# A change to a kernel

A Trainium2 kernel in Tile. Each change is traced through the code before it is run; then its result is given, and at the end why.

## The inputs

From the reference program:

~~~python
D_MODEL = 1024
BATCH = 1
SEQ = 1024
DEPTH = 1
GLA_HEADS = 4
GLA_DK = 64
GLA_DV = 128
GLA_KEY = GLA_HEADS * GLA_DK
GLA_VAL = GLA_HEADS * GLA_DV
GLA_RANK = 16
GLA_TAU = 16.0
GLA_CHUNK = 64
SGU_HEADS = 4
SGU_CHUNK = 128
SGU_W = 512
SGU_DH = SGU_W // SGU_HEADS
CONV_GROUPS = 4
CONV_W = 512
CONV_K = 3
N_BRANCH = 3
D_FF = 2816
FFN_CONV_K = 3
EPS = 1e-6
IN_SPLITS = (GLA_KEY, GLA_KEY, GLA_VAL, GLA_VAL, GLA_RANK, SGU_W, SGU_W, CONV_W, CONV_W, CONV_W, N_BRANCH * D_MODEL)
IN_COLS = 2 * GLA_KEY + 2 * GLA_VAL + GLA_RANK + 2 * SGU_W + 3 * CONV_W + N_BRANCH * D_MODEL
kernel_name = 'hybrid_gla_sgu_shortconv_convffn'
_first_inputs = setup_inputs
_narrow_inputs = setup_inputs
~~~

The reference program's inputs, by name, type and shape:

~~~text
x: float32 [1, 1024, 1024]
norm_mix: float32 [1, 1024]
w_in: float32 [1, 1024, 7184]
gla_w_alpha: float32 [1, 16, 256]
gla_b_alpha: float32 [1, 256]
gla_norm: float32 [1, 512]
gla_w_out: float32 [1, 512, 1024]
sgu_ln_g: float32 [1, 512]
sgu_ln_b: float32 [1, 512]
sgu_ws: float32 [1, 4, 128, 128]
sgu_bs: float32 [1, 4, 128]
sgu_w_out: float32 [1, 512, 1024]
conv_w: float32 [1, 3, 512]
conv_w_out: float32 [1, 512, 1024]
w_o: float32 [1, 1024, 1024]
norm_ffn: float32 [1, 1024]
ffn_w_up: float32 [1, 1024, 5632]
ffn_conv_w: float32 [1, 3, 5632]
ffn_conv_b: float32 [1, 5632]
ffn_w_down: float32 [1, 2816, 1024]
norm_final: float32 [1024]
~~~

## The kernel

This version passes the check below.

~~~python
from contextlib import ExitStack
import numpy as np
import concourse.bass as bass
import concourse.tile as tile
from concourse import mybir
from concourse._compat import with_exitstack
from concourse.masks import make_identity
F32 = mybir.dt.float32
F32R = mybir.dt.float32r
I32 = mybir.dt.int32
AF = mybir.ActivationFunctionType
ALU = mybir.AluOpType
P = 128
T = 1024
D = 1024
NK = D // P
NT = T // P
HALF = 512
D_FF = 2816
NF = D_FF // P
EPS = 1e-6
GROUPS = (6, 6, 6, 4)
C_Q, C_K, C_V, C_GO, C_AL, C_SU, C_SV, C_CB, C_CC, C_CX, C_GT = (
    0, 256, 512, 1024, 1536, 1552, 2064, 2576, 3088, 3600, 4112)
V_NM, V_NF, V_BA, V_GN, V_CW, V_FW, V_FB, V_N = 0, 8, 16, 18, 22, 34, 166, 210
def plan():
    names = ["wv0", "wv1", "wv2", "wv3"]
    names += ["cc0", "cx0", "cb0", "q0", "k0", "cc1", "cx1", "cb1", "q1", "k1",
              "cc2", "cx2", "cb2", "cc3", "cx3", "cb3"]
    def merge(b):
        r = []
        for dt in range(NK):
            r.append(f"gt{b}{dt}")
            if dt % 2 == 0:
                r.append(f"y{b}{dt}")
        return r
    names += merge(2) + [f"go{h}" for h in range(4)] + merge(0)
    names += ["sv0", "sv1", "sv2", "sv3"] + [f"su{h}" for h in range(4)] + merge(1)
    names += [f"wo{dt}" for dt in range(NK)]
    f0 = 0
    ups = []
    for gi, g in enumerate(GROUPS):
        ups.append([(f"fg{f}", f"fu{f}") for f in range(f0, f0 + g)])
        f0 += g
    for gi, g in enumerate(GROUPS):
        for f, pair in enumerate(ups[gi]):
            if gi == 0 or f > 0:
                names += list(pair)
        if gi + 1 < len(GROUPS):
            names += list(ups[gi + 1][0])
            names += [f"dn{gi}{dt}" for dt in range(NK)]
        else:
            names += [f"dr{f}" for f in range(f0 - g, f0)]
    return names
def width(name):
    if name.startswith("wv"):
        return 2 * 528
    if name.startswith("dn"):
        return GROUPS[int(name[2])] * P
    return 1024
def host_layout(inp):
    w_in = inp["w_in"][0]
    w_up = inp["ffn_w_up"][0]
    w_dn = inp["ffn_w_down"][0]
    outs = (inp["gla_w_out"][0], inp["sgu_w_out"][0], inp["conv_w_out"][0])
    cols = {"q": C_Q, "k": C_K, "go": C_GO, "su": C_SU, "cb": C_CB, "cc": C_CC, "cx": C_CX}
    def kt(w):
        n, c = w.shape
        return w.reshape(n // P, P, c).transpose(1, 0, 2).reshape(-1)
    starts = np.cumsum((0,) + GROUPS)
    parts = []
    for name in plan():
        if name[:2] == "wv":
            r = slice(256 * int(name[2]), 256 * int(name[2]) + 256)
            parts.append(kt(np.concatenate([w_in[r, C_AL:C_AL + 16], w_in[r, C_V:C_V + 512]], axis=1)))
        elif name[:2] == "sv":
            r = slice(256 * int(name[2]), 256 * int(name[2]) + 256)
            parts.append(kt(w_in[r, C_SV:C_SV + 512]))
        elif name[:2] == "gt":
            c = C_GT + int(name[2]) * D + int(name[3]) * P
            parts.append(kt(w_in[:, c:c + P]))
        elif name[:2] == "wo":
            c = int(name[2]) * P
            parts.append(kt(inp["w_o"][0][:, c:c + P]))
        elif name[:2] in ("fg", "fu"):
            c = int(name[2:]) * P + (D_FF if name[1] == "u" else 0)
            parts.append(kt(w_up[:, c:c + P]))
        elif name[:2] == "dn":
            g, c = int(name[2]), int(name[3]) * P
            parts.append(kt(w_dn[starts[g] * P:starts[g + 1] * P, c:c + P]))
        elif name[:2] == "dr":
            f = int(name[2:])
            parts.append(w_dn[f * P:f * P + P].reshape(-1))
        elif name[0] == "y":
            w = outs[int(name[1])]
            c = int(name[2]) * P
            parts.append(np.stack([w[:, c:c + P], w[:, c + P:c + 2 * P]])
                         .reshape(2, 4, P, P).transpose(2, 0, 1, 3).reshape(-1))
        else:
            h = int(name[-1])
            c = cols[name[:-1]] + h * P
            parts.append(kt(w_in[:, c:c + P]))
    wst = np.concatenate(parts)
    def pv(v):
        return v.reshape(-1, P).T
    fw, cw = inp["ffn_conv_w"][0], inp["conv_w"][0]
    vec = np.concatenate(
        [pv(inp["norm_mix"][0]), pv(inp["norm_ffn"][0]), pv(inp["gla_b_alpha"][0]), pv(inp["gla_norm"][0])]
        + [pv(cw[i]) for i in range(3)] + [pv(fw[i]) for i in range(3)] + [pv(inp["ffn_conv_b"][0])], axis=1)
    xt = inp["x"][0].reshape(NT, P, NK, P).transpose(0, 3, 2, 1)
    wst_t = inp["sgu_ws"][0].transpose(2, 0, 1)
    rows = np.concatenate([inp["sgu_ln_g"][0], inp["sgu_ln_b"][0], inp["sgu_bs"][0].reshape(-1), inp["norm_final"]])
    arr = {"wst": wst, "vec": vec, "xt": xt, "x": inp["x"][0], "ws": wst_t, "wal": inp["gla_w_alpha"][0], "rows": rows}
    return {k: np.ascontiguousarray(v) for k, v in arr.items()}
@with_exitstack
def trunk_kernel(ctx: ExitStack, tc: tile.TileContext, wst, vec, xt, x, ws, wal, rows, out):
    nc = tc.nc
    const = ctx.enter_context(tc.tile_pool(name="const", bufs=1))
    sm = ctx.enter_context(tc.tile_pool(name="sm", bufs=2))
    hpool = ctx.enter_context(tc.tile_pool(name="hpool", bufs=1))
    wpool = ctx.enter_context(tc.tile_pool(name="wpool", bufs=3))
    bpool = ctx.enter_context(tc.tile_pool(name="bpool", bufs=25))
    big = ctx.enter_context(tc.tile_pool(name="big", bufs=3, space=bass.MemoryType.PSUM))
    sml = ctx.enter_context(tc.tile_pool(name="sml", bufs=2, space=bass.MemoryType.PSUM))
    ctx.enter_context(tc.manual_schedule(engines={mybir.EngineType.SP}))
    def B(shape=(P, T), dt=F32, name="b"):
        return bpool.tile(list(shape), dt, name=name, tag="b")
    def PS():
        return big.tile([P, T], F32, name="ps", tag="ps")
    def PSS():
        return sml.tile([P, HALF], F32, name="pss", tag="pss")
    def f(ap):
        return ap.bitcast(F32)
    def mm(o, l, r, start, stop):
        nc.tensor.matmul(o, lhsT=l, rhs=r, start=start, stop=stop)
    names = plan()
    offs = {}
    o = 0
    for n in names:
        offs[n] = o
        o += P * width(n)
    shapes = {}
    ready = {}
    pos = [0]
    def prep_next():
        if pos[0] >= len(names):
            return
        n = names[pos[0]]
        pos[0] += 1
        w = width(n)
        raw = B((P, w), name="wbr") if n[:2] == "wv" else wpool.tile([P, w], F32, name="raw", tag="raw", bufs=2)
        nc.sync.dma_start(out=raw, in_=wst[offs[n]:offs[n] + P * w].rearrange("(p n) -> p n", p=P))
        if n[:2] in ("wv", "sv", "dr"):
            hi, lo = B((P, w), F32R, "wbh"), B((P, w), F32R, "wbl")
        else:
            hi = wpool.tile([P, w], F32R, name="whi", tag="whi")
            lo = wpool.tile([P, w], F32R, name="wlo", tag="wlo")
        nc.scalar.copy(hi, raw)
        eng = nc.vector if n in ("wv0", "wv2") else nc.gpsimd
        eng.tensor_tensor(lo, raw, f(hi), op=ALU.subtract)
        ready[n] = (hi, lo)
    def weights(n, ahead=2):
        i = names.index(n)
        while pos[0] < min(len(names), i + 1 + ahead):
            prep_next()
        return ready.pop(n)
    def kview(w, c=P):
        return tuple(t.rearrange("p (k c) -> p k c", c=c) for t in w)
    def dense(ps, w, mh, ml, halves=(0, 1), k0=0):
        hi, lo = w
        n = hi.shape[1]
        for k in range(n):
            for hf in halves:
                s = slice(hf * HALF, hf * HALF + HALF)
                mm(ps[:, s], hi[:, k], mh(k0 + k)[:, s], k == 0, False)
                mm(ps[:, s], hi[:, k], ml(k0 + k)[:, s], False, False)
                mm(ps[:, s], lo[:, k], mh(k0 + k)[:, s], False, k == n - 1)
    def split(t, eng=None):
        hi, lo = B(dt=F32R, name="hi"), B(dt=F32R, name="lo")
        nc.scalar.copy(hi, t)
        (eng or nc.vector).tensor_tensor(lo, t, f(hi), op=ALU.subtract)
        return hi, lo
    vecs = const.tile([P, V_N], F32, name="vecs")
    nc.sync.dma_start(out=vecs, in_=vec)
    eps = const.tile([P, 1], F32, name="eps")
    nc.vector.memset(eps, EPS)
    warm = const.tile([P, 1], F32, name="warm")
    nc.scalar.activation(warm, eps, AF.Sqrt)
    xps, xrows = [], []
    def load_x(c):
        xp = wpool.tile([P, NK, P], F32, name="xp", tag="wlo" if c % 2 else "whi")
        if c == 0:
            nc.sync.dma_start(out=xp[:, 0:4], in_=xt[c, :, 0:4])
            nc.sync.dma_start(out=xp[:, 4:8], in_=xt[c, :, 4:8])
        else:
            nc.sync.dma_start(out=xp, in_=xt[c])
        xps.append(xp)
    def load_rows(c):
        xr = wpool.tile([P, D], F32, name="xr", tag="raw", bufs=2)
        nc.sync.dma_start(out=xr, in_=x[c * P:c * P + P])
        xrows.append(xr)
    load_x(0)
    ident = const.tile([P, P], F32, name="ident")
    make_identity(nc, ident)
    ones = const.tile([P, P], F32, name="ones")
    nc.vector.memset(ones, 1.0)
    walpha = const.tile([16, 256], F32, name="walpha")
    mask = const.tile([P, P], F32, name="mask")
    nc.gpsimd.memset(mask, 1.0)
    nc.gpsimd.affine_select(mask, mask, pattern=[[1, P]], compare_op=ALU.is_ge, fill=0.0, base=0,
                            channel_multiplier=-1)
    nc.gpsimd.memset(mask[0:64, 64:128], 0.0)
    dec = const.tile([P, 2, 16], F32, name="dec")
    def col(i):
        return vecs[:, i:i + 1]
    h_hi = hpool.tile([P, NK, T], F32R, name="h_hi")
    h_lo = hpool.tile([P, NK, T], F32R, name="h_lo")
    rst = const.tile([P, NT], F32, name="rst")
    xhl = {}
    def scale_piece(c):
        xp = xps[c]
        eng = nc.vector if c < 2 else nc.gpsimd
        hi, lo = B((P, NK, P), F32R, "xgh"), B((P, NK, P), F32R, "xgl")
        parts = (slice(0, 4), slice(4, 8)) if c == 0 else (slice(0, 8),)
        for ks in parts:
            n = ks.stop - ks.start
            g = vecs[:, V_NM + ks.start:V_NM + ks.stop].unsqueeze(2).broadcast_to([P, n, P])
            eng.tensor_tensor(xp[:, ks], xp[:, ks], g, op=ALU.mult)
            nc.scalar.copy(hi[:, ks], xp[:, ks])
        for ks in parts:
            nc.vector.tensor_tensor(lo[:, ks], xp[:, ks], f(hi)[:, ks], op=ALU.subtract)
        xhl[c] = (xp, hi, lo)
    def rstd_of(rs, ps, n):
        nc.scalar.activation(rs, ps, AF.Sqrt, scale=1.0 / n, bias=eps)
        nc.vector.reciprocal(rs, rs)
    def spread(ps, j, r):
        mm(ps[:, j * P:j * P + P], r.broadcast_to([P, P]), ident, True, True)
    def rstd_piece(c):
        rs = rst[:, c:c + 1]
        nc.scalar.activation(xrows[c], xrows[c], AF.Square, accum_out=rs)
        rstd_of(rs, rs, D)
    def norm_piece(c):
        xg = xhl[c][0]
        cs = slice(c * P, c * P + P)
        ps = PSS()
        spread(ps, 0, rst[:, c:c + 1])
        nc.vector.tensor_tensor(xg, xg, ps[:, :P].unsqueeze(1).broadcast_to([P, NK, P]), op=ALU.mult)
        nc.scalar.copy(h_hi[:, :, cs], xg)
        nc.vector.tensor_tensor(h_lo[:, :, cs], xg, f(h_hi)[:, :, cs], op=ALU.subtract)
    def hh(k):
        return h_hi[:, k]
    def hl(k):
        return h_lo[:, k]
    vas = [B((P, 2, 528), name="va") for _ in range(4)]
    ET = mybir.EngineType
    ps = PSS()
    for _ in range(20):
        mm(ps[:, :P], ones, ones, True, True)
    with tc.manual_schedule(engines={ET.PE, ET.Activation, ET.DVE, ET.Pool}):
        scale_piece(0)
        wv = [kview(weights(f"wv{i}", 0), 528) for i in range(4)]
        load_rows(0)
        for c in range(1, NT):
            load_x(c)
            load_rows(c)
        nc.sync.dma_start(out=walpha, in_=wal)
        for c in range(NT):
            if c + 1 < NT:
                scale_piece(c + 1)
            rstd_piece(c)
            _, xh, xl = xhl[c]
            ps = PS()
            for i, (q, part) in enumerate(((0, 0), (1, 0), (0, 1), (2, 0), (1, 1), (3, 0), (2, 1), (3, 1))):
                w = wv[q][part]
                for k in (2 * q, 2 * q + 1):
                    for o0, i0, n in ((0, 0, 272), (HALF, 272, 256)):
                        r = w[:, k % 2, i0:i0 + n]
                        mm(ps[:, o0:o0 + n], xh[:, k], r, i == 0 and k == 0, i == 7 and k == 7)
                        if part == 0:
                            mm(ps[:, o0:o0 + n], xl[:, k], r, False, False)
            va = vas[c // 2]
            rs = rst[:, c:c + 1]
            nc.scalar.activation(va[:, c % 2, 0:272], ps[:, 0:272], AF.Copy, scale=rs)
            nc.scalar.activation(va[:, c % 2, 272:528], ps[:, HALF:HALF + 256], AF.Copy, scale=rs)
            if c == 1:
                norm_piece(0)
            if c > 0:
                norm_piece(c)
            if c == NT - 1:
                prep_next()
                prep_next()
    decays = {}
    def decay(p):
        ps = PS()
        for hf in range(2):
            s = slice(hf * HALF, hf * HALF + HALF)
            mm(ps[:, s], walpha[:, p * P:p * P + P], alrt[0:16, s], True, True)
        t1, t2 = B(name="t1"), B(name="t2")
        ba = col(V_BA + p)
        nc.scalar.activation(t2, ps, AF.Abs, bias=ba)
        nc.vector.tensor_scalar(t1, ps, ba, 0.0, op0=ALU.add, op1=ALU.min)
        nc.scalar.activation(t2, t2, AF.Exp, scale=-1.0)
        nc.scalar.activation(t2, t2, AF.Ln, bias=ones[:, 0:1])
        nc.vector.tensor_tensor(t1, t1, t2, op=ALU.subtract)
        reset = B(name="reset")
        nc.gpsimd.memset(reset, 1.0)
        nc.gpsimd.memset(reset.rearrange("p (n c) -> p n c", c=64)[:, :, 0:1], 0.0)
        b = B(name="cum")
        nc.vector.tensor_tensor_scan(b, reset, t1, 0.0, op0=ALU.mult, op1=ALU.add)
        b3 = b.rearrange("p (n c) -> p n c", c=64)
        ee = B(name="ee")
        nc.gpsimd.tensor_tensor(ee.rearrange("p (n c) -> p n c", c=64),
                                b3[:, :, 63:64].broadcast_to([P, 16, 64]), b3, op=ALU.subtract)
        nc.scalar.activation(dec[:, p], b3[:, :, 63], AF.Exp, scale=1.0 / 16.0)
        e1, e2 = B(name="e1"), B(name="e2")
        nc.scalar.activation(e1, b, AF.Exp, scale=1.0 / 16.0)
        nc.scalar.activation(e2, b, AF.Exp, scale=-1.0 / 16.0)
        nc.scalar.activation(ee, ee, AF.Exp, scale=1.0 / 16.0)
        decays[p] = (e1, e2, ee)
    qk = {}
    def qk_pair(p):
        e1, e2, ee = decays[p]
        w = kview(weights(f"q{p}"))
        ps = PS()
        dense(ps, w, hh, hl)
        nc.vector.scalar_tensor_tensor(e1, ps, 0.125, e1, op0=ALU.mult, op1=ALU.mult)
        w = kview(weights(f"k{p}"))
        ps = PS()
        dense(ps, w, hh, hl)
        nc.vector.tensor_tensor(e2, ps, e2, op=ALU.mult)
        nc.vector.tensor_tensor(ee, ps, ee, op=ALU.mult)
        qk[p] = (e1, e2, ee)
    ots = [None] * 4
    carry = {}
    def gla_unit(p, hf):
        q_t, k_t, k_e = qk[p]
        tk = [slice((hf * 4 + j) * P, (hf * 4 + j) * P + P) for j in range(4)]
        ps = PSS()
        for j in range(4):
            nc.tensor.transpose(out=ps[:, j * P:j * P + P], in_=k_e[:, tk[j]], identity=ident)
        kp = B((P, 4, P), name="kp")
        nc.scalar.copy(kp, ps.rearrange("p (j c) -> p j c", c=P))
        cps = [PSS(), PSS()]
        for j in range(4):
            c = hf * 4 + j
            va = vas[c // 2]
            for r in range(2):
                if c == 7 and r == 1:
                    continue
                rs = slice(r * 64, r * 64 + 64)
                for e in range(2):
                    h = p * 2 + e
                    mm(cps[r][e * 64:e * 64 + 64, j * P:j * P + P], kp[rs, j, e * 64:e * 64 + 64],
                       va[rs, c % 2, 16 + h * P:16 + h * P + P], True, True)
        st = carry.get(p)
        if st is None:
            st = B((P, 8, P), name="st")
        nx = B((P, 8, P), name="st") if hf == 0 else None
        for n in range(8):
            g = hf * 8 + n
            if g == 15:
                continue
            cs_ = cps[n % 2][:, (n // 2) * P:(n // 2) * P + P]
            dst = st[:, n + 1] if n < 7 else nx[:, 0]
            if g == 0:
                nc.vector.tensor_copy(dst, cs_)
            else:
                nc.vector.scalar_tensor_tensor(dst, st[:, n], dec[:, p, g:g + 1], cs_, op0=ALU.mult, op1=ALU.add)
        carry[p] = nx
        sps = [PSS(), PSS()]
        for j in range(4):
            for e in range(2):
                es = slice(e * 64, e * 64 + 64)
                mm(sps[e][:, j * P:j * P + P], k_t[es, tk[j]], q_t[es, tk[j]], True, True)
        scs = []
        for e in range(2):
            sc = B((P, 4, P), name="sc")
            nc.gpsimd.memset(sc, 0.0)
            nc.vector.copy_predicated(sc, mask.bitcast(I32).unsqueeze(1).broadcast_to([P, 4, P]),
                                      sps[e].rearrange("p (j c) -> p j c", c=P))
            scs.append(sc)
        for e in range(2):
            h = p * 2 + e
            es = slice(e * 64, e * 64 + 64)
            ps = PSS()
            for j in range(4):
                c = hf * 4 + j
                va = vas[c // 2]
                mm(ps[:, j * P:j * P + P], va[:, c % 2, 16 + h * P:16 + h * P + P], scs[e][:, j], True, False)
                for r in range(2):
                    if c == 0 and r == 0:
                        continue
                    n = 2 * j + r
                    mm(ps[:, n * 64:n * 64 + 64], st[es, n], q_t[es, c * P + r * 64:c * P + r * 64 + 64],
                       False, r == 1)
            if ots[h] is None:
                ots[h] = B(name="ot")
            nc.scalar.copy(ots[h][:, hf * HALF:hf * HALF + HALF], ps)
    yc = []
    cv = {}
    def conv_c(c):
        ps = PS()
        w = kview(weights(f"cc{c}"))
        dense(ps, w, hh, hl, halves=(0,))
        dense(ps, w, hh, hl, halves=(1,))
        cv[c] = B(name="cct")
        nc.scalar.copy(cv[c], ps)
    def conv_x(c):
        ps = PS()
        dense(ps, kview(weights(f"cx{c}")), hh, hl)
        z = B((P, T + 2), name="z")
        nc.gpsimd.memset(z[:, 0:2], 0.0)
        nc.vector.tensor_tensor(z[:, 2:T + 2], ps, cv[c], op=ALU.mult)
        y = B(name="y")
        nc.scalar.activation(y, z[:, 2:T + 2], AF.Identity, scale=col(V_CW + 8 + c))
        nc.vector.scalar_tensor_tensor(y, z[:, 1:T + 1], col(V_CW + 4 + c), y, op0=ALU.mult, op1=ALU.add)
        nc.vector.scalar_tensor_tensor(y, z[:, 0:T], col(V_CW + c), y, op0=ALU.mult, op1=ALU.add)
        cv[c] = y
    def conv_b(c):
        y = cv.pop(c)
        ps = PS()
        dense(ps, kview(weights(f"cb{c}")), hh, hl)
        nc.vector.tensor_tensor(y, ps, y, op=ALU.mult)
        yc.append(split(y))
    def conv(c):
        conv_c(c)
        conv_x(c)
        conv_b(c)
    conv_c(0)
    conv_x(0)
    alrt = B(name="alrt")
    for hf in range(2):
        ps = PSS()
        for j in range(4):
            c = hf * 4 + j
            nc.tensor.transpose(out=ps[0:16, j * P:j * P + P], in_=vas[c // 2][:, c % 2, 0:16], identity=ident)
        nc.scalar.copy(alrt[0:16, hf * HALF:hf * HALF + HALF], ps[0:16])
    decay(0)
    conv_b(0)
    qk_pair(0)
    gla_unit(0, 0)
    conv(1)
    gla_unit(0, 1)
    decay(1)
    qk_pair(1)
    gla_unit(1, 0)
    conv(2)
    gla_unit(1, 1)
    conv(3)
    ones_r = const.tile([P, P], F32R, name="ones_r")
    nc.vector.tensor_copy(ones_r, ones)
    def head_norm(h):
        sq = B(name="osq")
        nc.scalar.activation(sq, ots[h], AF.Square)
        hi, lo = split(sq)
        for hf in range(2):
            s = slice(hf * HALF, hf * HALF + HALF)
            ps = PSS()
            mm(ps, ones_r, hi[:, s], True, False)
            mm(ps, ones_r, lo[:, s], False, True)
            nc.scalar.activation(sq[:, s], ps, AF.Sqrt, scale=1.0 / P, bias=eps)
        nc.vector.reciprocal(sq, sq)
        nc.vector.scalar_tensor_tensor(ots[h], ots[h], col(V_GN + h), sq, op0=ALU.mult, op1=ALU.mult)
    for h in range(4):
        head_norm(h)
    merged = [None] * NK
    mhl = [None] * NK
    def merge(b, act):
        wy = None
        for dt in range(NK):
            ps = PS()
            dense(ps, kview(weights(f"gt{b}{dt}")), hh, hl)
            sg = B(name="sg")
            nc.scalar.activation(sg, ps, AF.Sigmoid)
            if dt % 2 == 0:
                wy = kview(weights(f"y{b}{dt}"))
            ps = PS()
            w = tuple(t[:, (dt % 2) * 4:(dt % 2) * 4 + 4] for t in wy)
            dense(ps, w, lambda k: act[k][0], lambda k: act[k][1])
            if b == 2:
                nc.vector.tensor_tensor(sg, ps, sg, op=ALU.mult)
                merged[dt] = sg
                continue
            nc.vector.tensor_tensor(sg, ps, sg, op=ALU.mult)
            m = merged[dt]
            if b == 0:
                nc.gpsimd.tensor_tensor(m, m, sg, op=ALU.add)
            else:
                nc.vector.tensor_tensor(m, m, sg, op=ALU.add)
                mhl[dt] = split(m)
    merge(2, yc)
    ya = []
    for h in range(4):
        ps = PS()
        dense(ps, kview(weights(f"go{h}")), hh, hl)
        sg = B(name="sgo")
        nc.scalar.activation(sg, ps, AF.Sigmoid)
        nc.vector.tensor_tensor(sg, ps, sg, op=ALU.mult)
        nc.vector.tensor_tensor(sg, sg, ots[h], op=ALU.mult)
        ya.append(split(sg))
    merge(0, ya)
    wsv = [kview(weights(f"sv{i}", 0), 512) for i in range(4)]
    lngb = B((P, 2, 512), name="lngb")
    nc.sync.dma_start(out=lngb.rearrange("p a c -> p (a c)"), in_=rows[0:1024].partition_broadcast(P))
    bst = B((P, 8, P), name="bst")
    nc.sync.dma_start(out=bst[:, 0:4].rearrange("p a c -> p (a c)"), in_=rows[1024:1536].partition_broadcast(P))
    nc.sync.dma_start(out=bst[:, 4:8], in_=ws)
    wsm = bst[:, 4:8]
    nc.gpsimd.affine_select(wsm, wsm, pattern=[[0, 4], [1, P]], compare_op=ALU.is_ge, fill=0.0, base=0,
                            channel_multiplier=-1)
    mvs = const.tile([P, NT, 2], F32, name="mvs")
    vns = [B((P, 2, 512), name="vn") for _ in range(4)]
    for c in range(NT):
        cs = slice(c * P, c * P + P)
        ps = PSS()
        for k in range(NK):
            hi, lo = wsv[k // 2]
            mm(ps, h_hi[:, k, cs], hi[:, k % 2], k == 0, False)
            mm(ps, h_hi[:, k, cs], lo[:, k % 2], False, False)
            mm(ps, h_lo[:, k, cs], hi[:, k % 2], False, k == NK - 1)
        vn = vns[c // 2][:, c % 2]
        nc.scalar.activation(vn, ps, AF.Gelu_apprx_tanh)
        st6 = sm.tile([P, 6], F32, name="st6")
        nc.vector.bn_stats(st6, vn)
        nc.vector.bn_aggr(mvs[:, c], st6)
    us = []
    for h in range(4):
        ps = PS()
        dense(ps, kview(weights(f"su{h}")), hh, hl)
        u = B(name="u")
        nc.scalar.activation(u, ps, AF.Gelu_apprx_tanh)
        us.append(u)
        if h == 0:
            rstd = const.tile([P, NT], F32, name="rstd")
            nc.scalar.activation(rstd, mvs[:, :, 1], AF.Sqrt, bias=eps)
            nc.vector.reciprocal(rstd, rstd)
            for c in range(NT):
                vn = vns[c // 2][:, c % 2]
                nc.vector.tensor_scalar(vn, vn, mvs[:, c, 0:1], rstd[:, c:c + 1], op0=ALU.subtract, op1=ALU.mult)
                nc.gpsimd.tensor_tensor(vn, vn, lngb[:, 0], op=ALU.mult)
                nc.gpsimd.tensor_tensor(vn, vn, lngb[:, 1], op=ALU.add)
    yb = []
    for h in range(4):
        ps = PS()
        for c in range(NT):
            mm(ps[:, c * P:c * P + P], vns[c // 2][:, c % 2, h * P:h * P + P], wsm[:, h], True, True)
        t = B(name="mx")
        nc.vector.tensor_tensor(t.rearrange("p (c t) -> p c t", t=P), ps.rearrange("p (c t) -> p c t", t=P),
                                bst[:, h].unsqueeze(1).broadcast_to([P, NT, P]), op=ALU.add)
        nc.vector.tensor_tensor(t, t, us[h], op=ALU.mult)
        yb.append(split(t))
    merge(1, yb)
    x2 = [None] * NK
    acc = B(name="acc")
    sums = [None, None]
    def wo_tile(dt, w, ps, halves):
        for hf in halves:
            dense(ps, w, lambda k: mhl[k][0], lambda k: mhl[k][1], halves=(hf,))
            s = slice(hf * HALF, hf * HALF + HALF)
            nc.vector.tensor_tensor(x2[dt][:, s], ps[:, s], x2[dt][:, s], op=ALU.add)
            if dt == 0:
                nc.scalar.activation(acc[:, s], x2[dt][:, s], AF.Square)
                continue
            sq = B((P, HALF), name="xsq")
            nc.scalar.activation(sq, x2[dt][:, s], AF.Square)
            eng = nc.gpsimd if dt < NK - 1 else nc.vector
            eng.tensor_tensor(acc[:, s], acc[:, s], sq, op=ALU.add)
            if dt == NK - 1:
                sums[hf] = PSS()
                for j in range(4):
                    mm(sums[hf][:, j * P:j * P + P], acc[:, hf * HALF + j * P:hf * HALF + j * P + P], ones, True, True)
    def load_x2(dt):
        x2[dt] = B(name="x2")
        nc.sync.dma_start(out=x2[dt].rearrange("p (c t) -> p c t", t=P), in_=xt[:, :, dt].rearrange("c p t -> p c t"))
    for dt in range(6):
        load_x2(dt)
        wo_tile(dt, kview(weights(f"wo{dt}")), PS(), (0, 1))
    load_x2(6)
    load_x2(7)
    w6, w7 = kview(weights("wo6")), kview(weights("wo7"))
    h_hi = hpool.tile([P, NK, T], F32R, name="h_hi")
    h_lo = hpool.tile([P, NK, T], F32R, name="h_lo")
    rst2 = const.tile([P, NT], F32, name="rst2")
    def norm_half(hf):
        s = slice(hf * HALF, hf * HALF + HALF)
        rs = rst2[:, hf * 4:hf * 4 + 4]
        rstd_of(rs, sums[hf].rearrange("p (j c) -> p j c", c=P)[:, :, 0], D)
        ps = PSS()
        for j in range(4):
            spread(ps, j, rst2[:, hf * 4 + j:hf * 4 + j + 1])
        for k in range(NK):
            t = B((P, HALF), name="h2")
            nc.vector.scalar_tensor_tensor(t, x2[k][:, s], col(V_NF + k), ps, op0=ALU.mult, op1=ALU.mult)
            nc.scalar.copy(h_hi[:, k, s], t)
            eng = nc.gpsimd if k % 2 else nc.vector
            eng.tensor_tensor(h_lo[:, k, s], t, f(h_hi)[:, k, s], op=ALU.subtract)
    p6, p7 = PS(), PS()
    wo_tile(6, w6, p6, (0,))
    wo_tile(7, w7, p7, (0,))
    wo_tile(6, w6, p6, (1,))
    norm_half(0)
    wo_tile(7, w7, p7, (1,))
    norm_half(1)
    def taps(ps, j):
        t = B(name="tap")
        nc.scalar.activation(t, ps, AF.Identity, scale=col(V_FW + 88 + j), bias=col(V_FB + j))
        nc.vector.scalar_tensor_tensor(t[:, 1:T], ps[:, 0:T - 1], col(V_FW + 44 + j), t[:, 1:T],
                                       op0=ALU.mult, op1=ALU.add)
        nc.vector.scalar_tensor_tensor(t[:, 2:T], ps[:, 0:T - 2], col(V_FW + j), t[:, 2:T],
                                       op0=ALU.mult, op1=ALU.add)
        return t
    act = {}
    def up_post(fi, pg, pu):
        tg = taps(pg, fi)
        nc.scalar.activation(tg, tg, AF.Silu)
        tu = taps(pu, NF + fi)
        nc.vector.tensor_tensor(tg, tg, tu, op=ALU.mult)
        act[fi] = split(tg)
    def up(fi):
        pg = PS()
        dense(pg, kview(weights(f"fg{fi}")), hh, hl)
        pu = PS()
        dense(pu, kview(weights(f"fu{fi}")), hh, hl)
        up_post(fi, pg, pu)
    wg0, wu0, wg1 = (kview(weights(n)) for n in ("fg0", "fu0", "fg1"))
    first = [PS(), PS(), PS()]
    for hf in range(2):
        for ps, w in zip(first, (wg0, wu0, wg1)):
            dense(ps, w, hh, hl, halves=(hf,))
    up_post(0, first[0], first[1])
    pu = PS()
    dense(pu, kview(weights("fu1")), hh, hl)
    up_post(1, first[2], pu)
    nfin = None
    f0 = 0
    for gi, g in enumerate(GROUPS):
        fs = list(range(f0, f0 + g))
        f0 += g
        for fi in fs:
            if fi not in act:
                up(fi)
        if gi + 1 < len(GROUPS):
            up(f0)
            for dt in range(NK):
                w = kview(weights(f"dn{gi}{dt}"))
                ps = PS()
                dense(ps, w, lambda k: act[fs[k]][0], lambda k: act[fs[k]][1])
                nc.vector.tensor_tensor(x2[dt], ps, x2[dt], op=ALU.add)
        else:
            wd = [weights(f"dr{fi}") for fi in fs]
            nfin = wpool.tile([P, D], F32, name="nfin", tag="wlo")
            nc.sync.dma_start(out=nfin, in_=rows[1536:2560].partition_broadcast(P))
            def tokens_major(c):
                ps = PS()
                for dt in range(NK):
                    nc.tensor.transpose(out=ps[:, dt * P:dt * P + P], in_=x2[dt][:, c * P:c * P + P], identity=ident)
                t = wpool.tile([P, D], F32, name="ot", tag="whi")
                nc.scalar.copy(t, ps)
                return t
            ot = tokens_major(0)
            for c in range(NT):
                cs = slice(c * P, c * P + P)
                ps = PS()
                fs_ = sm.tile([P, 4], F32, name="fss")
                sq = wpool.tile([P, D], F32, name="fsq", tag="raw", bufs=2)
                for hf in range(2):
                    s = slice(hf * HALF, hf * HALF + HALF)
                    for i, fi in enumerate(fs):
                        a, l = act[fi]
                        hi, lo = wd[i]
                        mm(ps[:, s], a[:, cs], hi[:, s], i == 0, False)
                        mm(ps[:, s], a[:, cs], lo[:, s], False, False)
                        mm(ps[:, s], l[:, cs], hi[:, s], False, i == g - 1)
                    nc.vector.tensor_tensor(ot[:, s], ps[:, s], ot[:, s], op=ALU.add)
                    nc.scalar.activation(sq[:, s], ot[:, s], AF.Square, accum_out=fs_[:, hf:hf + 1])
                    nc.vector.tensor_tensor(ot[:, s], ot[:, s], nfin[:, s], op=ALU.mult)
                nxt = tokens_major(c + 1) if c + 1 < NT else None
                nc.vector.tensor_tensor(fs_[:, 2:3], fs_[:, 0:1], fs_[:, 1:2], op=ALU.add)
                rstd_of(fs_[:, 2:3], fs_[:, 2:3], D)
                nc.scalar.activation(ot[:, 0:HALF], ot[:, 0:HALF], AF.Copy, scale=fs_[:, 2:3])
                nc.sync.dma_start(out=out[cs, 0:HALF], in_=ot[:, 0:HALF])
                nc.vector.tensor_scalar(ot[:, HALF:D], ot[:, HALF:D], fs_[:, 2:3], None, op0=ALU.mult)
                nc.sync.dma_start(out=out[cs, HALF:D], in_=ot[:, HALF:D])
                ot = nxt
_ORDER = ("wst", "vec", "xt", "x", "ws", "wal", "rows")
def kernel(**inputs):
    import concourse.bacc as _bacc
    import concourse.tile as _tile
    from concourse import mybir as _mybir
    from concourse.bass_utils import run_bass_kernel_spmd as _run
    laid = host_layout({k: np.asarray(v) for k, v in inputs.items()})
    nc = _bacc.Bacc("TRN2", target_bir_lowering=False, num_devices=1)
    arrays, args = {}, []
    for name in _ORDER:
        a = laid[name]
        arrays[f"in_{name}"] = a
        args.append(nc.dram_tensor(f"in_{name}", a.shape, _mybir.dt.from_np(a.dtype), kind="ExternalInput").ap())
    args.append(nc.dram_tensor("out_0", (T, D), _mybir.dt.float32, kind="ExternalOutput").ap())
    with _tile.TileContext(nc) as tc:
        trunk_kernel(tc, *args)
    r = _run(nc, [arrays], core_ids=[0])
    return r.results[0]["out_0"].reshape(1, T, D)
~~~

## The check

Each version is built for the chip and then run in the instruction-level simulator with its race detector on. The run must end, and the outputs must be finite and agree with the reference within bounds. A version can fail by a data race, a semaphore race, a deadlock, NaN or inf, wrong values, a read of memory that it has not written, or a refusal by the build. The simulator fills memory that was never written with NaN and refuses most reads of bytes that still belong to an earlier tile. Tile gives a tile its slot at its first write; tiles of one tag take their slots in the order in which the code first writes them, while other ready work may be reordered; a deadlock over slots is found when the kernel is built.

## Change 1, to the kernel above

~~~diff
--- before.py
+++ after.py
@@ -196,7 +196,7 @@
             nc.sync.dma_start(out=xp, in_=xt[c])
         xps.append(xp)
     def load_rows(c):
-        xr = wpool.tile([P, D], F32, name="xr", tag="raw", bufs=2)
+        xr = B(name="xr") if c % 2 else wpool.tile([P, D], F32, name="xr", tag="raw", bufs=2)
         nc.sync.dma_start(out=xr, in_=x[c * P:c * P + P])
         xrows.append(xr)
     load_x(0)
@@ -239,11 +239,14 @@
         rs = rst[:, c:c + 1]
         nc.scalar.activation(xrows[c], xrows[c], AF.Square, accum_out=rs)
         rstd_of(rs, rs, D)
+    spreads = {}
+    def spread_piece(c):
+        spreads[c] = PSS()
+        spread(spreads[c], 0, rst[:, c:c + 1])
     def norm_piece(c):
         xg = xhl[c][0]
         cs = slice(c * P, c * P + P)
-        ps = PSS()
-        spread(ps, 0, rst[:, c:c + 1])
+        ps = spreads.pop(c)
         nc.vector.tensor_tensor(xg, xg, ps[:, :P].unsqueeze(1).broadcast_to([P, NK, P]), op=ALU.mult)
         nc.scalar.copy(h_hi[:, :, cs], xg)
         nc.vector.tensor_tensor(h_lo[:, :, cs], xg, f(h_hi)[:, :, cs], op=ALU.subtract)
@@ -264,10 +267,9 @@
             load_x(c)
             load_rows(c)
         nc.sync.dma_start(out=walpha, in_=wal)
+        scale_piece(1)
+        rstd_piece(0)
         for c in range(NT):
-            if c + 1 < NT:
-                scale_piece(c + 1)
-            rstd_piece(c)
             _, xh, xl = xhl[c]
             ps = PS()
             for i, (q, part) in enumerate(((0, 0), (1, 0), (0, 1), (2, 0), (1, 1), (3, 0), (2, 1), (3, 1))):
@@ -278,16 +280,17 @@
                         mm(ps[:, o0:o0 + n], xh[:, k], r, i == 0 and k == 0, i == 7 and k == 7)
                         if part == 0:
                             mm(ps[:, o0:o0 + n], xl[:, k], r, False, False)
+            spread_piece(c)
+            if c + 2 < NT:
+                scale_piece(c + 2)
+            if c + 1 < NT:
+                rstd_piece(c + 1)
             va = vas[c // 2]
             rs = rst[:, c:c + 1]
             nc.scalar.activation(va[:, c % 2, 0:272], ps[:, 0:272], AF.Copy, scale=rs)
             nc.scalar.activation(va[:, c % 2, 272:528], ps[:, HALF:HALF + 256], AF.Copy, scale=rs)
-            if c == 1:
-                norm_piece(0)
-            if c > 0:
-                norm_piece(c)
-            if c == NT - 1:
-                prep_next()
+            norm_piece(c)
+            if c > 4:
                 prep_next()
     decays = {}
     def decay(p):
~~~

### Trace

1. The diff, in order.
 - Hunk 1, `load_rows`: odd `c` takes its row tile from `B` (bpool, tag "b", 25 slots). Even `c` keeps wpool tag "raw" with 2 slots. The DMA stays on `nc.sync`.
 - Hunk 2: new `spreads` and `spread_piece(c)`. The sml PSUM tile and the spread matmul leave `norm_piece`, which now pops the tile.
 - Hunk 3: `scale_piece(1)` and `rstd_piece(0)` move ahead of the loop.
 - Hunk 4: after the matmuls of `c` come `spread_piece(c)`, `scale_piece(c + 2)` and `rstd_piece(c + 1)`. `norm_piece(c)` runs in every trip. `prep_next()` runs once in each of trips 5, 6 and 7, instead of twice in trip 7.

2. Size and legality of the new row tile. `B(name="xr")` has the default shape [128, 1024] F32, equal to `x[c * P:c * P + P]`. The tag's largest tile is 2 * 528 = 1056 floats, so the slot does not grow. DMA into SBUF and a ScalarE Square in place are both legal.

3. PSUM. big uses 3 tiles of 2 banks and sml 2 tiles of 1 bank, so 8 banks in all. Each trip opens one sml tile in `spread_piece(c)` and its last read is the multiply in `norm_piece(c)` of the same trip. With two slots, the spread of trip 2 waits for the multiply of trip 0 or for an older release. For its data that multiply needs only `xg` and the spread of trip 0, and on its in-order stream it follows only earlier code. No cycle comes from here.

4. Who writes `rst[:, c]` before the spread reads it? `rstd_piece(0)` runs before the loop and `rstd_piece(c + 1)` in trip c, so trip 0 reads column 0, trip 4 reads column 4 (written in trip 3) and trip 7 reads column 7 (written in trip 6). `xhl[c]` is likewise filled: 0 and 1 before the loop, 2 in trip 0, 7 in trip 5. Every value exists under its name before use, and the arithmetic is unchanged.

5. The prefetch. `pos` is 4 after the four wv pieces. Trips 5, 6, 7 prepare cc0, cx0, cb0, leaving `pos` at 7. `weights("cc0")` wants `pos` at least 4 + 1 + 2 = 7, so it finds its entry. For whi, xp2 and xp4 are done by trip 5 and xp6 by `norm_piece(6)`, before the third whi tile is wanted. For wlo, xp5 is done in trip 5 and xp7 before cb0. For raw, xr4 is read out in trip 3 and xr6 in trip 5. These slots close.

6. Slot count of tag "b". Code order of first writes: xgh0, xgl0 (2); wbr, wbh, wbl four times (14); xr1, xr3, xr5, xr7 (18); xgh1, xgl1 (20); xgh2, xgl2 (22); va0 (23); xgh3, xgl3 (25). By the 26th the four wbr tiles are free. Capacity is not exceeded.

7. Order of first writes in tag "b". Do the new row tiles tie SP to the compute engines? Tiles of one tag are first written in code order. The code writes xr1, xr3, xr5 and xr7 in the load loop, before `scale_piece(1)` writes xgh1. So xgh1 may not be first written before xr5 and xr7 have been, free slots or not.

8. The SP stream. `ctx.enter_context(tc.manual_schedule(engines={mybir.EngineType.SP}))` keeps SP in code order: xp1, xr1, xp2, xr2, xp3, xr3, xp4, xr4, xp5, xr5, xp6, xr6, xp7, xr7, walpha. By slots:
 - xr0 and xr2 fill both "raw" slots, so xr4 waits for xr0 to be released.
 - xp0, xp2 and xp4 fill "whi", so xp6 waits for the last read of xp0, in `norm_piece(0)`.
 - xp1, xp3 and xp5 fill "wlo", so xp7 waits for `norm_piece(1)`.

9. What releases xr0? Its last use is `nc.scalar.activation(xrows[c], xrows[c], AF.Square, accum_out=rs)` in `rstd_piece(0)`. The inner `manual_schedule(engines={ET.PE, ET.Activation, ET.DVE, ET.Pool})` holds Activation in code order, and the code now reads `scale_piece(1)` and then `rstd_piece(0)`. Ahead of the Square of xr0 stands `nc.scalar.copy(hi[:, ks], xp[:, ks])` of `scale_piece(1)`, the first write of xgh1.

10. Closing the chain. The copy into xgh1 must follow the DMA into xr5. On SP that DMA follows xr4, which waits for a "raw" slot. The slot waits for the Square of xr0, and that Square follows the copy into xgh1 on Activation. This is a cycle. No buffer is short in "b"; the tag's order and the two in-order streams close it.

11. Could the cycle be avoided if the Square were free to move first? Then xr4 and xr5 could go, but xr7 lies behind xp6, which waits for `norm_piece(0)`. That piece's copy into h_hi follows the xgh1 copy on Activation, while xgh1 must follow xr7. A second cycle stands by itself, and xp7 behind `norm_piece(1)` gives a third.

12. Does the version before have the same knot? There every row tile was in "raw" and every xp in "whi" or "wlo", tags whose first writes in this stretch come from SP alone. The wbr DMAs in "b" stand ahead of every SP instruction that waits for a slot. xgh1 therefore depended on no blocked SP instruction, and the Square of xr0 could follow it. The new `B(name="xr")` introduces the tie.

13. Weighing. PSUM, values, first reads and the prefetch all hold. The cycle through xgh1, xr5, xr4 and xr0 does not depend on timing, because each edge is a fixed stream order, a tag order or a slot release. It is met when slots are assigned, before any simulation. The remaining doubt is whether tag order binds while "b" has free slots; the stated rule makes no exception. The forecast is a deadlock found by the build.

Verdict before the run: it deadlocks (chance of passing: 12 in 100).

### Result

The version deadlocked.

~~~text
DeadlockException: Deadlock detected!
Tile xr_178 (needed by I-179, InstDMACopy from kernel.py::200) is waiting for a slot of tag 'raw' of pool 'wpool' (bufs=2); all of that tag's slots are held by xr_162, xr_170.
If the tiles on a line above must be live at the same time, raise bufs= for their tag or give some of them another tag.
  line 702, in kernel: with _tile.TileContext(nc) as tc:
~~~

## Trying a fix

Step 10 holds: xr_178, whose DMA is I-179, is xr4, and xr_162 and xr_170 are xr0 and xr2, filling both slots of "raw". Step 11's later cycles must be cut too, so loads 4 to 7 move into the trips, behind the releases they need.

~~~diff
--- before.py
+++ after.py
@@ -264,5 +264,5 @@
         wv = [kview(weights(f"wv{i}", 0), 528) for i in range(4)]
         load_rows(0)
-        for c in range(1, NT):
+        for c in range(1, 4):
             load_x(c)
             load_rows(c)
@@ -291,4 +291,7 @@
             nc.scalar.activation(va[:, c % 2, 272:528], ps[:, HALF:HALF + 256], AF.Copy, scale=rs)
             norm_piece(c)
+            if c + 4 < NT:
+                load_x(c + 4)
+                load_rows(c + 4)
             if c > 4:
                 prep_next()
~~~

Each moved load now follows its slot's last read in the code: xr4 after rstd_piece(0), xp6 after norm_piece(0), xr6 after rstd_piece(2), xp7 after norm_piece(1). Every stream and tag edge then points forward. Loads 4 to 7 still precede scale_piece and rstd_piece. Tag "b" never gains live tiles, and no pool grows. The remaining risk is an untested fault later, such as in the spread or prefetch reordering. Chance of passing: 90 in 100.

The patched version passed the check.

The run confirms that the build orders every instruction and that the outputs agree with the reference; nothing was run on a chip. For the check, the patch cures the fault, and the change's pipeline order stays. It gives up some freedom: the DMA into xr5 now follows the first writes of xgh2, va0 and xgh3 in tag "b". Keeping load 4 before the loop looks possible too, but no run tested it.

## Why change 1 failed

The rule that decides the case is the one stated with the check: tiles of one tag are first written in code order, and free slots in "b" make no exception. Before the change, every row tile was in "raw", so no SP instruction that waits for a slot stood ahead of xgh1 in "b". The patch keeps odd row tiles in "b" but puts xr5 and xr7 after the compute work that frees the slots SP waits for.

On a chip. The build stops while the instructions are being ordered, so no program exists and nothing reaches a chip.

The trace in hindsight. The forecast was right, and by the real cause. Steps 7 to 10 decided it, and they hold, as do the recounts of first writes in "b", of `pos` and of the banks.

The doubt in step 13, whether tag order binds with free slots, is settled: otherwise the Square could run and free xr0. Step 11's further cycles through xp6 and xp7 were not reported. The patched version lacks them, since it loads xp6 in trip 2 and xp7 in trip 3, after `norm_piece(0)` and `norm_piece(1)`.

To carry over. When a change moves a DMA-filled tile into a tag that compute engines also write first, follow the tag's first-write order together with each manually scheduled stream. Free slots do not help if an early first write in that tag sits behind a DMA waiting for a slot that a later compute instruction must release.
